# Layer-1 attention: finer interleaving of the query and gate weight streams, with gate, rope and key-preparation steps moved to match

A Trainium2 kernel in Tile, reviewed for correctness before it was run.

## The reference

~~~python
import jax, jax.numpy as jnp
from jax import lax
import numpy as np
D_MODEL = 2048
BATCH = 1
SEQ = 256
DEPTH = 2
GRID_W = 64
CTX_LEN = 256
N_MIXERS = 3
EXPAND = 2
D_BRANCH = EXPAND * D_MODEL
FNET_GROUPS = 16
FNET_GROUP_DIM = D_BRANCH // FNET_GROUPS
ATTN_HEAD_DIM = 64
ATTN_Q_HEADS = D_BRANCH // ATTN_HEAD_DIM
ATTN_KV_HEADS = 8
ATTN_GROUP = ATTN_Q_HEADS // ATTN_KV_HEADS
WINDOW = 128
ATTN_BLOCK = 128
ROPE_BASE = 10000.0
GMLP_CHUNK = 128
GMLP_GROUPS = 16
GMLP_GROUP_DIM = D_BRANCH // GMLP_GROUPS
EPS = 1e-6
NEG_INF = -1e30
kernel_name = 'hybrid_fnet_swa_gmlp_prefix_dit'
def _rmsnorm(x, g):
    x32 = x.astype(jnp.float32)
    y = x32 * lax.rsqrt(jnp.mean(x32 * x32, axis=-1, keepdims=True) + EPS)
    return (y * g.astype(jnp.float32)).astype(x.dtype)
def _layernorm(x, g, b):
    x32 = x.astype(jnp.float32)
    mu = jnp.mean(x32, axis=-1, keepdims=True)
    var = jnp.mean(jnp.square(x32 - mu), axis=-1, keepdims=True)
    y = (x32 - mu) * lax.rsqrt(var + EPS)
    return (y * g.astype(jnp.float32) + b.astype(jnp.float32)).astype(x.dtype)
def _rope_half(xp, pos):
    nf = xp.shape[-1] // 2
    inv = ROPE_BASE ** (-jnp.arange(nf, dtype=jnp.float32) / nf)
    ang = pos[:, None] * inv[None, :]
    cos = jnp.cos(ang)[None, :, None, :]
    sin = jnp.sin(ang)[None, :, None, :]
    x1, x2 = xp[..., :nf], xp[..., nf:]
    return jnp.concatenate([x1 * cos - x2 * sin, x1 * sin + x2 * cos], axis=-1)
def _axial_rope(x, rows, cols):
    half = x.shape[-1] // 2
    x32 = x.astype(jnp.float32)
    out = jnp.concatenate([_rope_half(x32[..., :half], rows), _rope_half(x32[..., half:], cols)], axis=-1)
    return out.astype(x.dtype)
def _fourier_branch(h, w_in, w_mix):
    b, n, _ = h.shape
    u, z = jnp.split(h @ w_in, 2, axis=-1)
    ug = u.reshape(b, n, FNET_GROUPS, FNET_GROUP_DIM).astype(jnp.float32)
    f = jnp.fft.fft2(ug, axes=(1, 3), norm='ortho').real.astype(h.dtype)
    f = jnp.einsum('bngc,gcd->bngd', f, w_mix).reshape(b, n, D_BRANCH)
    return f * jax.nn.silu(z)
def _gmlp_branch(h, w_in, w_s, b_s, ln_g, ln_b):
    b, n, _ = h.shape
    uv, z = jnp.split(h @ w_in, [2 * D_BRANCH], axis=-1)
    u, v = jnp.split(jax.nn.gelu(uv), 2, axis=-1)
    v = _layernorm(v, ln_g, ln_b)
    vc = v.reshape(b, n // GMLP_CHUNK, GMLP_CHUNK, GMLP_GROUPS, GMLP_GROUP_DIM)
    s = jnp.einsum('gst,bktgc->bksgc', w_s, vc) + b_s.T[:, :, None]
    return u * s.reshape(b, n, D_BRANCH) * jax.nn.silu(z)
def _attend_with_sink(q, k, v, sink, mask=None):
    s = jnp.einsum('bqhgd,bkhd->bhgqk', q, k).astype(jnp.float32) * (ATTN_HEAD_DIM ** -0.5)
    if mask is not None:
        s = jnp.where(mask, s, NEG_INF)
    sk = jnp.broadcast_to(sink.astype(jnp.float32)[None, :, :, None, None], s.shape[:-1] + (1,))
    p = jax.nn.softmax(jnp.concatenate([s, sk], axis=-1), axis=-1)[..., :-1]
    return jnp.einsum('bhgqk,bkhd->bqhgd', p.astype(v.dtype), v)
def _attention_branch(h, hc, w_in, sink, rows, cols, need_ctx):
    b, n, _ = h.shape
    lc = hc.shape[1]
    kvw = ATTN_KV_HEADS * ATTN_HEAD_DIM
    q, k, v, z = jnp.split(h @ w_in, [D_BRANCH, D_BRANCH + kvw, D_BRANCH + 2 * kvw], axis=-1)
    kc, vc = jnp.split(hc @ w_in[:, D_BRANCH:D_BRANCH + 2 * kvw], 2, axis=-1)
    kc = kc.reshape(b, lc, ATTN_KV_HEADS, ATTN_HEAD_DIM)
    vc = vc.reshape(b, lc, ATTN_KV_HEADS, ATTN_HEAD_DIM)
    sink = sink.reshape(ATTN_KV_HEADS, ATTN_GROUP)
    q = _axial_rope(q.reshape(b, n, ATTN_Q_HEADS, ATTN_HEAD_DIM), rows, cols)
    k = _axial_rope(k.reshape(b, n, ATTN_KV_HEADS, ATTN_HEAD_DIM), rows, cols)
    v = v.reshape(b, n, ATTN_KV_HEADS, ATTN_HEAD_DIM)
    nb = n // ATTN_BLOCK
    qb = q.reshape(b, nb, ATTN_BLOCK, ATTN_KV_HEADS, ATTN_GROUP, ATTN_HEAD_DIM)
    def band(t):
        tp = jnp.pad(t, ((0, 0), (ATTN_BLOCK, ATTN_BLOCK), (0, 0), (0, 0)))
        tp = tp.reshape(b, nb + 2, ATTN_BLOCK, ATTN_KV_HEADS, ATTN_HEAD_DIM)
        return jnp.concatenate([tp[:, :-2], tp[:, 1:-1], tp[:, 2:]], axis=2)
    kw, vw = band(k), band(v)
    q_off = jnp.arange(ATTN_BLOCK)
    k_off = jnp.arange(3 * ATTN_BLOCK) - ATTN_BLOCK
    ctx_mask = jnp.ones((ATTN_BLOCK, lc), dtype=bool)
    def block(args):
        qi, ki, vi, blk = args
        qpos = blk * ATTN_BLOCK + q_off
        kpos = blk * ATTN_BLOCK + k_off
        valid = (jnp.abs(qpos[:, None] - kpos[None, :]) <= WINDOW) & ((kpos >= 0) & (kpos < n))[None, :]
        mask = jnp.concatenate([valid, ctx_mask], axis=1)
        keys = jnp.concatenate([ki, kc], axis=1)
        vals = jnp.concatenate([vi, vc], axis=1)
        return _attend_with_sink(qi, keys, vals, sink, mask)
    o = lax.map(block, (jnp.moveaxis(qb, 1, 0), jnp.moveaxis(kw, 1, 0), jnp.moveaxis(vw, 1, 0), jnp.arange(nb)))
    y = jnp.moveaxis(o, 0, 1).reshape(b, n, D_BRANCH) * jax.nn.silu(z)
    if not need_ctx:
        return y, None
    qc = (hc @ w_in[:, :D_BRANCH]).reshape(b, lc, ATTN_KV_HEADS, ATTN_GROUP, ATTN_HEAD_DIM)
    zc = hc @ w_in[:, D_BRANCH + 2 * kvw:]
    oc = _attend_with_sink(qc, kc, vc, sink).reshape(b, lc, D_BRANCH)
    return y, oc * jax.nn.silu(zc)
def setup_inputs(seed: int = 0) -> dict:
    key = jax.random.key(seed)
    ks = jax.random.split(key, 18)
    n_of = [len(range(m, DEPTH, N_MIXERS)) for m in range(N_MIXERS)]
    kvw2 = 2 * ATTN_KV_HEADS * ATTN_HEAD_DIM
    def nrm(k, shape, s):
        return jax.random.normal(k, shape, jnp.float32) * s
    return {
        'x': nrm(ks[0], (BATCH, SEQ, D_MODEL), 1.0),
        'c': nrm(ks[1], (BATCH, D_MODEL), 1.0),
        'ctx': nrm(ks[2], (BATCH, CTX_LEN, D_MODEL), 1.0),
        'c_ctx': nrm(ks[3], (D_MODEL,), 1.0),
        'norm_g': 1.0 + nrm(ks[4], (DEPTH, D_MODEL), 0.02),
        'ada_w': nrm(ks[5], (DEPTH, D_MODEL, 3 * D_MODEL), 0.5 * D_MODEL ** -0.5),
        'ada_b': nrm(ks[6], (DEPTH, 3 * D_MODEL), 0.02),
        'w_out': nrm(ks[7], (DEPTH, D_BRANCH, D_MODEL), D_BRANCH ** -0.5),
        'fnet_w_in': nrm(ks[8], (n_of[0], D_MODEL, 2 * D_BRANCH), D_MODEL ** -0.5),
        'fnet_w_mix': nrm(ks[9], (n_of[0], FNET_GROUPS, FNET_GROUP_DIM, FNET_GROUP_DIM), FNET_GROUP_DIM ** -0.5),
        'attn_w_in': nrm(ks[10], (n_of[1], D_MODEL, 2 * D_BRANCH + kvw2), D_MODEL ** -0.5),
        'attn_sink': nrm(ks[11], (n_of[1], ATTN_Q_HEADS), 0.5),
        'gmlp_w_in': nrm(ks[12], (n_of[2], D_MODEL, 3 * D_BRANCH), D_MODEL ** -0.5),
        'gmlp_w_s': nrm(ks[13], (n_of[2], GMLP_GROUPS, GMLP_CHUNK, GMLP_CHUNK), GMLP_CHUNK ** -0.5),
        'gmlp_b_s': 1.0 + nrm(ks[14], (n_of[2], GMLP_GROUPS, GMLP_CHUNK), 0.02),
        'gmlp_ln_g': 1.0 + nrm(ks[15], (n_of[2], D_BRANCH), 0.02),
        'gmlp_ln_b': nrm(ks[16], (n_of[2], D_BRANCH), 0.02),
        'final_g': 1.0 + nrm(ks[17], (D_MODEL,), 0.02),
    }
def reference(x, c, ctx, c_ctx, norm_g, ada_w, ada_b, w_out, fnet_w_in, fnet_w_mix, attn_w_in, attn_sink,
              gmlp_w_in, gmlp_w_s, gmlp_b_s, gmlp_ln_g, gmlp_ln_b, final_g):
    n = x.shape[1]
    ROWS = n // GRID_W
    rows = jnp.repeat(jnp.arange(ROWS, dtype=jnp.float32), GRID_W)
    cols = jnp.tile(jnp.arange(GRID_W, dtype=jnp.float32), ROWS)
    xc = ctx
    for i in range(DEPTH):
        kind, j = i % N_MIXERS, i // N_MIXERS
        need_ctx = i < DEPTH - 1
        shift, scale, gate = jnp.split((jax.nn.silu(c) @ ada_w[i] + ada_b[i])[:, None, :], 3, axis=-1)
        h = _rmsnorm(x, norm_g[i]) * (1 + scale) + shift
        hc = None
        if need_ctx or kind == 1:
            shift_c, scale_c, gate_c = jnp.split(jax.nn.silu(c_ctx) @ ada_w[i] + ada_b[i], 3)
            hc = _rmsnorm(xc, norm_g[i]) * (1 + scale_c) + shift_c
        if kind == 0:
            y = _fourier_branch(h, fnet_w_in[j], fnet_w_mix[j])
            yc = _fourier_branch(hc, fnet_w_in[j], fnet_w_mix[j]) if need_ctx else None
        elif kind == 1:
            y, yc = _attention_branch(h, hc, attn_w_in[j], attn_sink[j], rows, cols, need_ctx)
        else:
            y = _gmlp_branch(h, gmlp_w_in[j], gmlp_w_s[j], gmlp_b_s[j], gmlp_ln_g[j], gmlp_ln_b[j])
            yc = (_gmlp_branch(hc, gmlp_w_in[j], gmlp_w_s[j], gmlp_b_s[j], gmlp_ln_g[j], gmlp_ln_b[j])
                  if need_ctx else None)
        x = x + gate * (y @ w_out[i])
        if need_ctx:
            xc = xc + gate_c * (yc @ w_out[i])
    return _rmsnorm(x, final_g)
_drawn_inputs = setup_inputs
def setup_inputs(seed=0):
    import zlib
    import numpy as np
    out = dict(_drawn_inputs(seed))
    spreads = {}
    factors = {'ctx': 4.084, 'norm_g': 8.0, 'ada_b': 4.499, 'attn_sink': 8.0, 'final_g': 2.823}
    for name, (base, spread) in spreads.items():
        noise = np.random.default_rng([zlib.crc32(name.encode()), seed]).standard_normal(out[name].shape)
        drawn = base * np.exp(spread * noise) if base else spread * noise
        out[name] = __import__('jax').numpy.asarray(drawn.astype(out[name].dtype))
    for name, factor in factors.items():
        out[name] = (out[name] * factor).astype(out[name].dtype)
    return out
~~~

## The kernel before

This version passed the check below.

Parts that the change does not touch are left out, as marked.

~~~python
from contextlib import ExitStack, contextmanager, nullcontext
import numpy as np
import concourse.bass as bass
import concourse.tile as tile
from concourse import mybir
from concourse._compat import with_exitstack
from concourse.masks import make_identity
F32 = mybir.dt.float32
F32R = mybir.dt.float32r
F16 = mybir.dt.float16
AF = mybir.ActivationFunctionType
ALU = mybir.AluOpType
AX = mybir.AxisListType
P = 128
D = 2048
KT = D // P
DB = 4096
NB = DB // P
N = 256
G = 16
GD = 256
EPS = 1e-6
PS = 32768.0
# ... lines 24 to 26 left out
def tile_dit(ctx: ExitStack, tc: tile.TileContext, a: dict, out: bass.AP):
    nc = tc.nc
    V, S, PE, GP = nc.vector, nc.scalar, nc.tensor, nc.gpsimd
    const = ctx.enter_context(tc.tile_pool(name="const", bufs=1))
    rawp = ctx.enter_context(tc.tile_pool(name="raw", bufs=3))
    wsp = ctx.enter_context(tc.tile_pool(name="ws", bufs=6))
    actp = ctx.enter_context(tc.tile_pool(name="act", bufs=33))
    pp = ctx.enter_context(tc.tile_pool(name="ps", bufs=8, space=bass.MemoryType.PSUM))
    dram = ctx.enter_context(tc.tile_pool(name="dram", bufs=1, space=bass.MemoryType.DRAM))
    sp_engine = mybir.EngineType.SP
    def psum():
        return pp.tile([P, 512], F32, tag="ps", name="ps")
    def raw(src, q=None):
        t = rawp.tile([P, D], F32, tag="raw", name="raw")
# ... lines 41 to 44 left out
    def act(dt=F32):
        return actp.tile([P, 512], dt, tag="act", name="act")
    def cload(name, shape, q=None, pool=const):
        t = pool.tile(shape, F32, tag=name, name=name)
# ... lines 49 to 54 left out
    def half_split(t, i):
        h = wsp.tile([P, 1024], F32R, tag="ws", name="wh")
        l = wsp.tile([P, 1024], F32R, tag="ws", name="wl")
        split(h, l, t[:, i * 1024 : (i + 1) * 1024])
        return h, l
    def tiny(dt=F32, n=1, tag="tn"):
        return adap.tile([P, n], dt, tag=tag, name="tn", bufs=12 if tag == "tn" else 3)
    def squares(t, c):
        for i in range(2):
            junk = actp.tile([P, 1024], BF16, tag="act", name="sq")
# ... lines 65 to 108 left out
    def split16(t, i, up):
        w = wsp.tile([P, 2, 1024], F16, tag="ws", name="wf")
# ... lines 111 to 120 left out
    def rsqrt(pool, src, w, tag, ahead=None, high=None):
        v = pool.tile([P, w], F32, tag=tag + "v", name=tag + "v")
        t = pool.tile([P, w], F32, tag=tag + "s", name=tag + "s")
        r = pool.tile([P, w], F32, tag=tag + "r", name=tag + "r")
# ... lines 125 to 136 left out
    ident = const.tile([P, P], F32, name="ident")
    make_identity(nc, ident)
    ones = const.tile([P, 1], F32, name="ones")
    GP.memset(ones, 1.0)
    mhalf, pow_end = const.tile([P, 4], F32, name="mhalf"), [None]
# ... lines 142 to 147 left out
    gs0 = const.tile([P, KT, 2], F32, name="gs0")
    sh0 = const.tile([P, KT, 2], F32, name="sh0")
    gt0 = const.tile([P, KT, 2], F32, name="gt0")
    gs1 = const.tile([P, KT, 2], F32, name="gs1")
    sh1 = const.tile([P, KT, 2], F32, name="sh1")
    gt1 = const.tile([P, KT, 1], F32, name="gt1")
# ... lines 154 to 160 left out
    def fold_uh(v, g, kh):
        m = wsp.tile([P, 8, 127], F32, tag="ws", name="wm")
        fold_end[0] = V.tensor_tensor(m, v[:, :, 0, :], v[:, :, 1, :], op=ALU.subtract).ins
        if g < 2:
            t = wsp.tile([P, 8, 127], F32, tag="ws", name="wp")
            V.tensor_tensor(t, v[:, :, 0, :], v[:, :, 1, :], op=ALU.add)
            return t, m
        if kh == 0 and g > 2:
            V.tensor_tensor(v[:, :, 0, :], v[:, :, 0, :], v[:, :, 1, :], op=ALU.add)
        else:
# ... lines 171 to 173 left out
    def split_part(nm, t):
        l = wfp.tile([P, 8, 127], F32R, tag="wf", name=f"w{nm}l")
        h = wfp.tile([P, 8, 127], F32R, tag="wf", name=f"w{nm}h")
# ... lines 177 to 181 left out
    adap = lay0.enter_context(tc.tile_pool(name="ada", bufs=1))
    r_bc = adap.tile([P, 512], F32, name="r_bc")
    c32 = adap.tile([P, KT, 32], F32, name="c32")
    onesb = adap.tile([P, P], BF16, name="onesb")
    GP.memset(onesb, 1.0)
    nrm = adap.tile([P, 42], F32, name="nrm")
# ... lines 188 to 193 left out
    sx = sta.enter_context(tc.tile_pool(name="sx", reuse_waits="tile", bufs=1))
    with tc.tile_pool(name="st", reuse_waits="tile", bufs=1, side="right") as st:
        xn = [sx.tile([P, D], F32, name=f"xn{t}") for t in range(4)]
        for t in range(4):
            nc.sync.dma_start(xn[t], a["x2"][t * P : (t + 1) * P, :])
        ss = st.tile([P, 4], F32, name="ss")
        rr = st.tile([P, 4], F32, name="rr")
        f0 = st.tile([P, KT, 2], F32, name="f0")
        sh16 = st.tile([P, KT, 2], F32, name="sh16")
        dump = st.tile([P, D], F32, tag="raw2", name="dump", bufs=2)
        sxd = std.enter_context(tc.tile_pool(name="sxd", reuse_waits="tile", bufs=1, side="right"))
        dm = sxd.tile([P, 2, N], F32, name="dm")
        nc.scalar.dma_start(dm, a["dmat"])
        dh = sxd.tile([P, 4, N], F32R, name="dh")
        dl = sxd.tile([P, 4, N], F32R, name="dl")
# ... lines 209 to 215 left out
        def raw_st(src, until, slots=7, kind=None):
            slot = min([r for r in ring[:slots] if kind in (None, r[0])], key=lambda r: r[1])
            slot[1] = until
            if slot[0] == "raw":
                return raw(src)
            t = (st if slot[0] == "raw2" else sxd).tile([P, D], F32, tag=slot[0], name=slot[0], bufs=2)
# ... lines 222 to 240 left out
        def ada_rows():
            rows = st.tile([P, 512], F32, tag="rows", name="rows")
# ... lines 243 to 266 left out
        def x_split(nb, ss_=(0, 1)):
            for s in ss_:
                hl = [wsp.tile([P, 1024], F32R, tag="ws", name=n_) for n_ in ("xh", "xl")]
# ... lines 270 to 308 left out
        def u_step(g, nm, k):
            c0, c1 = dict(m=(128, 256), p=(0, 130))[nm]
            if k == 0:
                if nm == "m" and g < 2:
                    if not both:
                        both.append(psum())
# ... lines 315 to 319 left out
            h, l = hx[k]
            return mm3(ou[g][nm], wh[:, k % 8, :], wl[:, k % 8, :], h[:, :, c0:c1], l[:, :, c0:c1], k == 0 and (g, nm) != (1, "m"), k == KT - 1 and (g, nm) != (0, "m"))
        def sp_step(k):
            if k == 0:
# ... lines 324 to 343 left out
        def opening_step(p):
# ... lines 345 to 376 left out
            if us_:
                for k in us_:
                    dft_unit(k, (1,))
                    evac_dft(k)
            elif p > 6 and fl[1]:
                fill_pe(fl[1])
            for k in range(8):
                if k // 4 * 4 + 2 == p:
                    scale_hx(k)
            if p % 4 == 0 and p:
                fix_f0(p // 4 - 1)
        uload = {4: (0, 0), 6: (1, 0), 7: (0, 1)}
# ... lines 389 to 392 left out
        wfp = us.enter_context(tc.tile_pool(name="wfp", reuse_waits="tile", bufs=8))
# ... lines 394 to 404 left out
        ua = us.enter_context(tc.tile_pool(name="ua", reuse_waits="tile", bufs=2))
        m_end = [None] * 3
        def load_m(g):
            m = ua.tile([P, 2, GD], F32, tag="m", name="m", bufs=1)
            nc.scalar.dma_start(m, a["wm"][g])
            mt = wsp.tile([P, 2, GD], F32, tag="ws", name="mt")
            lr = ua.tile([P, 2, GD], F32R, tag="ml", name="ml")
            mh = ua.tile([P, 2, GD], F32R, tag="mh", name="mh")
# ... lines 413 to 424 left out
            pqh = ua.tile([P, 512], F32R, tag="pqh", name="pqh")
            pql = ua.tile([P, 512], F32R, tag="pql", name="pql")
            split(pqh, pql, o)
            sp = ua.tile([96, GD], F32R, tag="sp", name="sp")
# ... lines 429 to 431 left out
        cst = ua.tile([P, 4, P], F32, name="cst", bufs=1)
        nc.scalar.dma_start(cst, a["cst"])
        ch = ua.tile([P, 4, P], F32R, name="ch", bufs=1)
        cl = ua.tile([P, 4, P], F32R, name="cl", bufs=1)
        mk = cload("mk", [96, G], nc.scalar, adap)
        wsr = wsp.tile([P, 512], F32, tag="ws", name="wsr")
# ... lines 438 to 450 left out
        spw = wsp.tile([P, 1024], F32R, tag="ws", name="spw")
# ... lines 452 to 484 left out
        def split_ws(nm, t):
            l = wsp.tile([P, 8, 127], F32R, tag="ws", name=f"w{nm}l")
            h = wsp.tile([P, 8, 127], F32R, tag="ws", name=f"w{nm}h")
            split(h, l, t)
            return h, l
        def fold_2(kh, nm):
# ... lines 491 to 494 left out
            m = wsp.tile([P, 8, 127], F32, tag="ws", name="wm")
# ... lines 496 to 538 left out
    fd = [dram.tile([P, 512], F32, name=f"fd{b}") for b in range(NB)]
    up = us.enter_context(tc.tile_pool(name="up", reuse_waits="tile", bufs=2))
# ... lines 541 to 546 left out
    asp = up.tile([96, 2, 130], F32R, name="asp", bufs=1)
    ea = adap.tile([P, 1], F32, name="ea")
    def h_bound(gs, sh, short=True):
        m = adap.tile([P, 2], F32, name="hm")
# ... lines 551 to 560 left out
    for g in range(G):
        for j in {13: (8, 9), 14: (10, 11)}.get(g, (g - 5,) if 5 <= g < 13 else ()):
            t = up.tile([P, 1024], F32, name="pz", tag="pz", bufs=1)
# ... lines 564 to 598 left out
        if g == 0:
            am = []
            for i in range(2):
                mh = up.tile([P, 2, P], F32R, name=f"mh{i}", bufs=1)
                ml = up.tile([P, 2, P], F32R, name=f"ml{i}", bufs=1)
# ... lines 604 to 649 left out
        ph = up.tile([127, 2, 130], F32R, tag="aph", name="aph")
        pl = up.tile([127, 2, 130], F32R, tag="apl", name="apl")
        split(ph, pl, oa["p"])
        evacs.append((last_cast[0], last_sub[0]))
        def mix(g=g, mh=mh, ml=ml, ph=ph, pl=pl, pqh=pqh, pql=pql, sp=sp):
            for db in range(2):
# ... lines 656 to 664 left out
                gsb = up.tile([P, 2, P], F32, tag="gsb", name="gsb")
                S.copy(gsb, gv)
                ft = up.tile([P, 2, N], F32, tag="ft", name="ft")
# ... lines 668 to 683 left out
    def ada_jobs():
        for pieces in ((0,), (1, 2, 3)):
            for kh in range(2):
                cb = adap.tile([P, 2, 1024], F32, tag="cb", name="cb")
                with tc.issue_after(hs_end[2]):
                    nc.gpsimd.dma_start(cb, a["crow"][:, kh].broadcast_to([P, 2, 1024]))
                with tc.issue_after(hs_end[1]):
                    S.activation(cb, cb, AF.Silu)
                order = [(i, fg) for i in pieces for fg in range(8)]
                if kh == 1 and len(pieces) == 3:
                    thirds = [(3, fg) for fg in range(8)]
                    order = order[:4] + [o for pair in zip(order[4:12], thirds) for o in pair] + order[12:16]
                if True:
                    for i, fg in order:
                        for f in range(2):
                            q = slice(f * 1024, f * 1024 + 1024)
                            if f == 0:
                                wf = adat.tile([P, 1024], F32, tag="zr", name="zr", bufs=2)
                                nc.sync.dma_start(wf, a["adw"][i, kh, fg][:, q])
                            else:
                                wf = wsp.tile([P, 1024], F32, tag="ws", name="wa")
                                nc.gpsimd.dma_start(wf, a["adw"][i, kh, fg][:, q])
                            for s in range(2 if i < 3 else 1):
                                V.tensor_tensor_reduce(junk if s == 0 and i < 3 else wf, wf, cb[:, s], 1.0, 0.0, ALU.mult, ALU.add, acc[:, i, kh, fg * 2 + f, s : s + 1])
                        if kh == 1 and fg == 7:
                            ada_done(i)
                        yield
# ... lines 711 to 714 left out
    adat = lay0.enter_context(tc.tile_pool(name="adat", bufs=1))
    junk = adat.tile([P, 1024], F32, name="junk")
    acc = adat.tile([P, 4, 2, KT, 2], F32, name="acc")
    scn = adat.tile([P, 108], F32, name="scn")
# ... lines 719 to 763 left out
    with tc.tile_pool(name="yp", reuse_waits="tile", bufs=32) as ypool:
        ys = []
        for b in range(NB):
            y = ypool.tile([P, 512], F32, tag="y", name="y")
# ... lines 768 to 770 left out
        def make_hs(k):
            xt = act()
            hs_end[2] = nc.gpsimd.dma_start(xt, a["xT"][:, k, :]).ins
            hl = actp.tile([P, 1024], F16, tag="act", name="act")
# ... lines 775 to 784 left out
        def y_split0(i):
            for j in range(2):
                k = i % 16 * 2 + j
                if k < 28:
                    if i < 16:
                        t = (ypool if k > 1 else actp).tile([P, 1024], F16, tag="y" if k > 1 else "act", name="y")
# ... lines 791 to 799 left out
        if True:
# ... lines 801 to 841 left out
            for b in range(4, NB):
# ... lines 843 to 852 left out
                for k in range(KT):
                    if k == 1 and b + 1 < NB:
                        with tc.issue_after(r):
                            sc[b + 1] = weight_scale(sb[b + 1], ea)
# ... lines 857 to 896 left out
        hbd = dram.tile([P, 2], F32, name="hbd")
# ... lines 898 to 921 left out
        for i in range(32):
# ... lines 923 to 957 left out
            for j, b in [(j, b) for b in range(8) for j in range(2)] if edge else [(j, b) for j in range(2) for b in range(8)]:
                q = slice(b * P, (b + 1) * P)
                last = i == 31 and (j, b) == (1, 7)
                if last:
                    sums.append(psum())
# ... lines 963 to 965 left out
                with tc.issue_after(st_end[0]) if last else nullcontext():
                    e = mm3(o[b], w[j][0][:, q], w[j][1][:, q], *yy[i, j], kg + j == 0, kg * 2 + j == NB - 1)
                if kg == 15 and j == 1:
                    evac0(sw * 8 + b, o[b])
    V.tensor_reduce(yq[:, 16:17], scn[:, 4:22], axis=AX.X, op=ALU.add)
    fine = yq[:, 31:32].bitcast(I32)
    x1d = dram.tile([2, P, D], F32, name="x1d")
    gated = dram.tile([1, D], F32, name="gated")
    kd = dram.tile([2, 4, P, 512], F32, name="kd")
# ... lines 975 to 984 left out
    ssum = [const.tile([P, 4], F32, name=f"ssum{i}") for i in range(2)]
    for d, b in zip(ssum, sums):
        V.tensor_reduce(d, b.rearrange("p (i t c) -> p t i c", i=2, t=4)[:, :, :, 0], axis=AX.X, op=ALU.add)
    r4h = const.tile([P, 4], F32R, name="r4h")
    r4l = const.tile([P, 4], F32R, name="r4l")
# ... lines 990 to 992 left out
    with tc.issue_after(st_end[0]):
        o = psum()
        PE.transpose(o[0:KT, 0:P], gt1.rearrange("p k s -> p (k s)"), ident)
        gr = const.tile([KT, P], F32, name="gr")
# ... lines 997 to 1002 left out
    for t in range(4):
        for i, rp in enumerate((r4h, r4l)):
            bc_end = PE.matmul(r_ps[t // 2][:, t % 2 * P : (t % 2 + 1) * P], rp[:, t : t + 1].broadcast_to([P, P]), identr, start=i == 0 and t % 2 == 0, stop=i == 1 and t % 2 == 1).ins
    with tc.issue_after(bc_end):
        x1_turn(1, 2)
    lay0.close()
    l1c = ctx.enter_context(tc.tile_pool(name="l1c", reuse_waits="tile", bufs=1))
# ... lines 1010 to 1012 left out
    nsink = l1c.tile([P, 64], F32, name="nsink")
    V.tensor_scalar(nsink, sink, -1.0, None, op0=ALU.mult)
    V.tensor_scalar(sink, sink, -float(np.log(PS)), None, op0=ALU.add)
    def roped(dst, src, tb, pool, tag="rt", eng=V, tab=rope):
        t2 = pool.tile([P, 512], F32, tag=tag, name="rt")
# ... lines 1018 to 1025 left out
    with tc.tile_pool(name="h1", reuse_waits="tile", bufs=12) as h1p:
        hz, zx = [], []
        v01, vs = [], []
        dsc = h1p.tile([P, 8], F32, name="dsc", bufs=1)
        ksc = h1p.tile([P, 7], F32, name="ksc", bufs=1)
        kx, ku, hdn = (ksc[:, c : c + 1] for c in (4, 5, 6))
        sqs1 = h1p.tile([P, 8, 2], F32, name="sqs1", bufs=1)
        ident16 = h1p.tile([P, P], F16, name="ident16", bufs=1)
        S.copy(ident16, ident)
        kT = []
        with tc.tile_pool(name="kvp", reuse_waits="tile", bufs=2) as kvp:
            ends = []
            oner = kvp.tile([P, P], F32R, name="oner", bufs=1)
            S.activation(oner, ident, AF.Identity, bias=1.0, scale=0.0)
            for k in range(KT):
                if k % 2 == 0:
                    zx.append(h1p.tile([P, 1024], F16, tag="h1", name="hzx"))
                z2 = zx[k // 2][:, k % 2 * 512 : k % 2 * 512 + 512], kvp.tile([P, 512], F16, tag="hz", name="hz", bufs=16)
                t = kvp.tile([P, 512], F32, tag="ht", name="ht")
# ... lines 1045 to 1061 left out
            scn = kvp.tile([P, 27], F32, name="scn", bufs=1)
# ... lines 1063 to 1069 left out
            def loads2(n):
                for j in [next(scans1) for _ in range(n)]:
                    t = kvp.tile([P, 1024], F32, tag="pz", name="pz", bufs=4)
# ... lines 1073 to 1131 left out
            dn = [actp.tile([P, 4, 2, 64], F32, tag="act", name="dn") for _ in range(2)]
            for i in range(2):
                V.tensor_scalar(dn[i].bitcast(I32), ex[:, i * N : (i + 1) * N].rearrange("p (h d) -> p h d", d=64).unsqueeze(2).broadcast_to([P, 4, 2, 64]), 23, None, op0=ALU.logical_shift_left)
            for tb in range(4):
                t = vs[tb][0]
                va = actp.tile([P, 8, P], F16, tag="act", name="v")
# ... lines 1138 to 1142 left out
        def layer1_f32(sl):
            xt = [sl.tile([P, D], F32, name=f"xt{tb}") for tb in range(2)]
            hT = sl.tile([P, KT, N], F32, name="hT")
            yT = sl.tile([P, NB, N], F32, name="yT")
            kv = [sl.tile([P, 4, 512], F32, name=f"kv{i}") for i in range(2)]
            tab = sl.tile([P, 2, 2, 64], F32, name="tab")
            s1 = sl.tile([P, 2], F32, name="s1")
            sm = sl.tile([P, 3], F32, name="sm", bufs=2)
# ... lines 1151 to 1154 left out
            for tb in range(2):
                nc.sync.dma_start(xt[tb], x1d[tb])
                n = rawp.tile([P, D], F32, tag="raw", name="raw")
# ... lines 1158 to 1163 left out
            def head(h, r, q, kT, v, oo):
                pT = wsp.tile([P, 4, N], F32, tag="ws", name="pT")
                for tb in range(2):
                    o = psum()
                    PE.matmul(o, q[r, tb * P : (tb + 1) * P], kT[r, :], start=True, stop=True)
                    m = sl.tile([P, 3], F32, tag="sm", name="m", bufs=2)
# ... lines 1170 to 1182 left out
            for hk in range(8):
# ... lines 1184 to 1189 left out
                qT = wsp.tile([P, 4, N], F32, tag="ws", name="qT")
# ... lines 1191 to 1197 left out
                two = actp.tile([P, 4, 2, 64], F32, tag="act", name="two")
# ... lines 1199 to 1219 left out
            for nm, kn, c0, cn in (("wo1a", 4, 0, 1), ("wo1b", 2, 512, 2), ("wo1c", 4, 1536, 1)):
                o = [[psum() for _ in range(cn)] for _ in range(2)]
                for kg in range(NB // kn):
                    w = wsp.tile([P, 1024], F32, tag="ws", name="w"), wsp.tile([P, 1024], F32, tag="ws", name="w")
# ... lines 1224 to 1237 left out
            for tb in range(2):
                n = rawp.tile([P, D], F32, tag="raw", name="raw")
# ... lines 1240 to 1245 left out
        with tc.tile_pool(name="at", reuse_waits="tile", bufs=2) as at:
# ... lines 1247 to 1253 left out
            def y_split(k):
                t = act(F32R) if k < 8 else (h1p if k < 28 else fin[0]).tile([P, 512], F32R, tag="h1" if k < 28 else "ys", name="ys", bufs=12 if k < 28 else 4)
# ... lines 1256 to 1275 left out
            def y_half(j):
                t = fin[0].tile([P, 1024], F16, tag="yf", name="yf", bufs=12)
# ... lines 1278 to 1283 left out
            def w_scaled(t, i):
                h, l = (wsp.tile([P, 1024], F32R, tag="ws", name=n_) for n_ in ("wh", "wl"))
# ... lines 1286 to 1289 left out
            def o1_step(k, os_, wh, wl):
                while len(yh) <= min(k + 4, NB - 1) and (len(yh) < 28 or fin):
                    y_split(len(yh))
                for tb in range(2):
# ... lines 1294 to 1308 left out
            def prep_kk(hk):
                kkh = at.tile([P, 512], F16, tag="kkh", name="kkh")
                kkl = at.tile([P, 512], F16, tag="kkl", name="kkl")
# ... lines 1312 to 1318 left out
            def q_squares(hk, oq):
                sq = at.tile([P, 2, 3], F32, tag="sq", name="sq")
                qt = at.tile([P, 8, 2, P], F16, tag="qt", name="qt")
                qq[hk] = qt, sq[:, :, 2]
                qw[hk] = oq, sq, [act(), act()]
                for tb in range(2):
                    S.activation(act(), oq[tb], AF.Square, scale=dnk, accum_out=sqs1[:, hk, tb : tb + 1])
            def q_scale(hk):
                x, up, sc = (qw[hk][1][:, :, c] for c in range(3))
                V.tensor_scalar(x, sqs1[:, hk], 2.0**-70, None, op0=ALU.max)
                V.tensor_scalar(x.bitcast(I32), x.bitcast(I32), 24, 23, op0=ALU.logical_shift_right, op1=ALU.logical_shift_left)
                V.tensor_scalar(up.bitcast(I32), x.bitcast(I32), -1.0, 204.0 * 2**23, op0=ALU.mult, op1=ALU.add)
                V.tensor_scalar(sc.bitcast(I32), x.bitcast(I32), kx.bitcast(I32), -30.0 * 2**23 - 2.0**31, op0=ALU.add, op1=ALU.add)
            def q_rope(hk, tb):
                roped(qw[hk][2][tb], qw[hk][0][tb], tb, actp, "act")
            def q_parts(hk, tb):
                qt, qr, up = qq[hk][0], qw[hk][2][tb], qw[hk][1][:, tb, 1:2]
                f = actp.tile([P, 1024], F16, tag="act", name="fq")
                S.activation(f[:, 0:512], qr, AF.Copy, scale=up)
                V.scalar_tensor_tensor(f[:, 512:1024], qr, up, f[:, 0:512], op0=ALU.mult, op1=ALU.subtract)
                if hk:
                    nc.sync.dma_start_transpose(qt[:, :, tb, :], f)
                else:
                    pe_turn(qt, f, tb)
            def pe_turn(ft, f, tb):
                o = pp.tile([P, 8, P], F16, tag="ps", name="ps")
                for j in range(8):
                    pe_last[0] = PE.transpose(o[:, j, :], f[:, j * P : (j + 1) * P], ident16).ins
                return (S.copy if tb == 0 else V.tensor_copy)(ft[:, :, tb, :], o).ins
            pe_last, chain = [None], {}
            @contextmanager
            def in_order():
                traced = nc.cur_bb.bb.instructions
                n = len(traced)
                yield
                for i in traced[n:]:
                    if i.engine in (last_cast[0].engine, last_sub[0].engine, sp_engine):
                        if i.engine in chain:
                            tc.add_manual_dep(i, chain[i.engine], mybir.DependencyInfo(mybir.DependencyClass.NoSync, mybir.DependencyReason.DATA), reason="issue_after")
                        chain[i.engine] = i.name
            order = [("q", 0)]
            for hk in range(8):
                if hk < 7:
                    order.append(("q", hk + 1))
                order += [("z", b) for b in range(hk * 4, hk * 4 + 4)]
            srcs = [(kind, n, i) for kind, n in order for i in range(4 if kind == "q" else 1)]
            ulist = [(kind, n, i * 2 + j) for kind, n, i in srcs for j in range(2)] + [("o", n, 0) for n in range(14)]
            wq_, rt, wt, oq_, oz_ = {}, {}, {}, {}, {}
            def load(r):
                if r < len(srcs):
                    kind, n, i = srcs[r]
                    rt[r] = raw(a["wq"][n, i] if kind == "q" else a["wz1"][n])
                elif r < len(srcs) + 7:
                    rt[r] = raw(a["wo1a"][r - len(srcs)])
            def wtile(j, w, dt):
                if j % 4 == 3:
                    return at.tile([P, w], dt, tag="wx", name="wx", bufs=2)
                return wsp.tile([P, w], dt, tag="ws", name="wf")
            def cast(r):
                if r < len(srcs):
                    h, l = wtile(r, D, F16), wtile(r, D, F16)
                    last_cast[0] = S.activation(h, rt[r], AF.Copy, scale=upk).ins
                    wt[r] = h, l
            def sub(r):
                if r < len(srcs):
                    h, l = wt[r]
                    last_sub[0] = V.scalar_tensor_tensor(l, rt[r], upk, h, op0=ALU.mult, op1=ALU.subtract).ins
                    load(r + 3)
            def o_split(u):
                n = ulist[u][1]
                h, l = (wtile(n, 1024, F32R) for _ in range(2))
                split(h, l, rt[len(srcs) + n // 2][:, n % 2 * 1024 : n % 2 * 1024 + 1024])
                wt["o", n] = h, l
                if n % 2:
                    load(len(srcs) + n // 2 + 3)
            def emit_unit(p):
                if p >= len(ulist):
                    return
                kind, n, i = ulist[p]
                with tc.issue_after(pe_last[0]) if pe_last[0] else nullcontext():
                    if kind == "o":
                        if n == 0:
                            oA.extend([psum(), psum()])
                        h, l = wt.pop(("o", n))
                        for j in range(2):
                            pe_last[0] = o1_step(n * 2 + j, oA, *(t[:, j * 512 : (j + 1) * 512] for t in (h, l)))
                        return
                    h, l = (t[:, p % 2 * 1024 : p % 2 * 1024 + 1024] for t in wt[p // 2])
                    if kind == "q":
                        if i == 0:
                            oq_[n] = [psum(), psum()]
                        for j in range(2):
                            k = i * 2 + j
                            q = slice(j * 512, (j + 1) * 512)
                            for tb in range(2):
                                t = hz[k][0]
                                pe_last[0] = mm3(oq_[n][tb], t[:, tb * P : (tb + 1) * P], t[:, N + tb * P : N + (tb + 1) * P], h[:, q], l[:, q], k == 0, k == KT - 1)
                    else:
                        if (n % 2, i) == (0, 0):
                            oz_[n // 2] = psum()
                        o = oz_[n // 2][:, n % 2 * N : n % 2 * N + N]
                        for k in range(i * 8, i * 8 + 8):
                            q = slice((k % 8) * P, (k % 8 + 1) * P)
                            t = hz[k][0]
                            pe_last[0] = mm3(o, h[:, q], l[:, q], t[:, 0:N], t[:, N : 2 * N], k == 0, k == KT - 1)
            def gate(m):
                th = at.tile([P, 512], F32, tag="th", name="th", bufs=2)
                S.activation(th, oz_[m], AF.Tanh, scale=hdn)
                V.scalar_tensor_tensor(th, th, 1.0, oz_.pop(m), op0=ALU.add, op1=ALU.mult)
                szs[m] = th
            def emit_y(m):
                y1.append(act())
                V.scalar_tensor_tensor(y1[m], obs.pop(m), dsc[:, m // 2 : m // 2 + 1], szs.pop(m), op0=ALU.mult, op1=ALU.mult)
            def stage_s(b):
                hk, j = b // 4, b % 4
                kkh, kkl = kk[hk]
                qt, sc = qq[hk]
                pt = {}
                mx, sm, es = (at.tile([P, 2, 2], F32, tag=n_, name=n_) for n_ in ("mx", "sm", "es"))
                so = {}
                for tb in range(2):
                    for hh in range(2):
                        so[hh, tb] = psum()
                    for n, (jj, kx_) in enumerate(((j, kkh), (4 + j, kkh), (j, kkl))):
                        for hh in range(2):
                            r = slice(hh * 64, hh * 64 + 64)
                            pe_last[0] = PE.matmul(so[hh, tb], qt[r, jj, tb, :], kx_[r, :], start=n == 0, stop=n == 2).ins
                    for hh in range(2):
                        o = so[hh, tb]
                        V.tensor_tensor_reduce(o, o, mask[:, tb, :], sc[:, tb : tb + 1], nsink[:, 2 * b + hh : 2 * b + hh + 1], ALU.add, ALU.min, mx[:, hh, tb : tb + 1])
                for tb in range(2):
                    for hh in range(2):
                        pt[hh, tb] = at.tile([P, 512], F32, tag="p", name="p", bufs=4)
                        S.activation(pt[hh, tb], so[hh, tb], AF.Exp, bias=mx[:, hh, tb : tb + 1], scale=-1.0, accum_out=sm[:, hh, tb : tb + 1])
                for hh in range(2):
                    S.activation(es[:, hh], mx[:, hh], AF.Exp, bias=sink[:, 2 * b + hh : 2 * b + hh + 1])
                yield
                V.scalar_tensor_tensor(sm, sm, 1.0 / PS, es, op0=ALU.mult, op1=ALU.add)
                V.reciprocal(sm, sm)
                yield
                ft = [at.tile([P, 8, 2, P], F16, tag="ft", name="ft", bufs=4) for _ in range(2)]
                fs = {}
                for tb in range(2):
                    for hh in range(2):
                        if b < 31:
                            f = at.tile([P, 1024], F16, tag="f", name="f", bufs=4)
                        else:
                            f = actp.tile([P, 1024], F16, tag="act", name="f")
# ... lines 1467 to 1473 left out
            def stage_o(blk, pair):
                hk = blk // 4
                if blk % 2 == 0:
                    obs[blk // 2] = psum()
                oo = obs[blk // 2][:, blk % 2 * N : blk % 2 * N + N]
                steps = [(kb, c, j) for kb in range(4) for c, j in ((0, kb), (64, kb), (0, 4 + kb))]
                for n, (kb, c, j) in enumerate(steps):
                    for hh, ft in enumerate(pair):
                        pe_last[0] = PE.matmul(oo[hh * 64 : hh * 64 + 64, :], v01[kb][:, hk, c : c + 64], ft[:, j, :, :].rearrange("p t q -> p (t q)"), start=n == 0, stop=n == len(steps) - 1).ins
            qw = {}
            for r in range(3):
                load(r)
            for r in range(6):
                cast(r)
                sub(r)
                emit_unit(r * 2)
                if r == 1:
                    for hp in range(4):
                        k_turn(hp)
                if r == 2:
                    for half in range(2):
                        d_turn(half)
                    with tc.issue_after(last_cast[0]):
                        prep_kk(0)
                emit_unit(r * 2 + 1)
                if r == 3:
                    q_squares(0, oq_[0])
                    q_rope(0, 0)
                    q_scale(0)
                    q_rope(0, 1)
            for tb in range(2):
                q_parts(0, tb)
            for r in (6, 7):
                cast(r)
                sub(r)
            cast(8)
            pts = {}
            for b in range(33):
                p = 12 + 4 * b
                hk = b // 4
                with in_order():
                    if b % 4 in (2, 3) and b < 32:
                        gate(hk * 2 + b % 4 - 2)
                    if b == 31:
                        out_scale()
                    if b < 32:
                        with tc.issue_after(pe_last[0]):
                            st_ = stage_s(b)
                            next(st_)
                    if b % 2 and b > 2:
                        emit_y((b - 3) // 2)
                    if b % 4 == 3 and hk < 7:
                        q_parts(hk + 1, 1)
                    if b < 32:
                        next(st_)
                    while len(yh) < {27: 6, 28: 12, 29: 16, 30: 20, 31: 28}.get(b, 0):
                        y_split(len(yh))
                    if p + 4 < 128:
                        sub(p // 2 + 2)
                    elif p + 4 < len(ulist):
                        o_split(p + 4)
                    if b < 32:
                        pts[b] = next(st_)
                    if p + 4 < 128:
                        cast(p // 2 + 3)
                        sub(p // 2 + 3)
                        cast(p // 2 + 4)
                    else:
                        for u in range(p + 5, min(p + 8, len(ulist))):
                            o_split(u)
                    if b % 4 == 1 and hk < 7:
                        q_squares(hk + 1, oq_[hk + 1])
                        q_rope(hk + 1, 0)
                        q_scale(hk + 1)
                    if b % 4 == 2 and hk < 7:
                        q_rope(hk + 1, 1)
                        q_parts(hk + 1, 0)
                        prep_kk(hk + 1)
                    if b % 2 and 4 < b < 28:
                        y_sums(min((b - 3) // 2, 12))
                    for u in range(4 if b < 32 else 1):
                        emit_unit(p + u)
                    if b:
                        ft, fs = pts.pop(b - 1)
                        if fs:
                            with tc.issue_after(pe_last[0]):
                                for (hh, tb), f in fs.items():
                                    turned[tb] = pe_turn(ft[hh], f, tb)
                            emit_unit(p + 1)
                        with tc.issue_after(pe_last[0]):
                            stage_o(b - 1, ft)
                    if b == 32:
                        emit_y(15)
            kg1[0] = 14
        with tc.tile_pool(name="fin", reuse_waits="tile", bufs=1) as fp:
            fin.append(fp)
            gbc = fp.tile([P, D], F32, name="gbc")
            nc.gpsimd.dma_start(gbc, gated.broadcast_to([P, D]))
            x2 = [[], []]
            def x2_load(c):
                for tb in range(2):
                    x2[tb].append(act())
                    nc.gpsimd.dma_start(x2[tb][c], x1d[tb, :, c * 512 : (c + 1) * 512])
            x2_load(0)
            fg = fp.tile([P, D], F32, name="fg")
            nc.gpsimd.dma_start(fg, a["fg"].broadcast_to([P, D]))
            ss = fp.tile([P, 9], F32, name="ss")
            sum_end = [None]
            def evac(tb, cb, o, c0=0, c1=512, col=None, square=True):
                col = tb * 4 + cb if col is None else col
                q, qx = slice(cb * 512 + c0, cb * 512 + c1), slice(c0, c1)
                t, x = act()[:, 0 : c1 - c0], x2[tb][cb][:, qx]
                V.tensor_tensor(t, o[:, qx], gbc[:, q], op=ALU.mult)
                sum_end[0] = V.tensor_tensor(x, x, t, op=ALU.add).ins
                if square:
# ... lines 1589 to 1605 left out
            def check():
                m = fp.tile([P, 64], F32, name="wm")
                c = fp.tile([P, 4], F32, name="ck")
                for i, d in enumerate(smp):
                    S.activation(d, d, AF.Square)
                    V.tensor_reduce(m[:, i * 32 : i * 32 + 32], d.rearrange("p (n c) -> p n c", c=16), axis=AX.X, op=ALU.add)
# ... lines 1612 to 1649 left out
            def finish(tb):
                s2, v, t2, r = (fp.tile([P, 1], F32, tag=n_, name=n_, bufs=2) for n_ in ("s2", "fv", "ft", "fr"))
# ... lines 1652 to 1661 left out
                wide = rawp.tile([P, D], F32, tag="raw", name="wide")
                for c, c0, c1 in ((2, 0, 256), (0, 0, 512), (2, 256, 512), (3, 0, 512), (1, 0, 512)):
# ... lines 1664 to 1674 left out
                    else:
                        S.activation(t, t, AF.Copy, scale=r)
                    (nc.scalar if tb and c == 1 else nc.sync).dma_start(out[tb * P : (tb + 1) * P, q], t)
            held = []
            for kg in range(8):
# ... lines 1680 to 1684 left out
                else:
                    w = []
                    for i in range(2):
                        if kg * 2 + i < 13:
                            for j in range(2):
# ... lines 1690 to 1697 left out
                                hl = actp.tile([P, 1024], F16, tag="act", name="wf")
# ... lines 1699 to 1724 left out
    with tc.If(rv == 0), tc.tile_pool(name="sl", bufs=1) as sl:
# ... lines 1726 to 1803 left out
_OUT = (N, D)
def kernel(**inputs):
# ... lines 1806 to 1810 left out
    aps = {k: nc.dram_tensor(f"in_{k}", v.shape, F32, kind="ExternalInput").ap() for k, v in arrays.items()}
    out = nc.dram_tensor("out_0", _OUT, F32, kind="ExternalOutput").ap()
# ... lines 1813 to 1817 left out
~~~

## The change

The attention loop streams 64 weight sources through load, cast, subtract and matmul units. The change alternates two query sources with two gate sources instead of running four of each, so that a gate bank finishes in every second trip. A `zend` map records the trip in which each gate pair completes, and the gate activation follows one trip later. Query squares and both rope halves move to trip 2 of each head group, both `q_parts` calls to trip 3 and `prep_kk` to trip 1, and the gate buffer gets a third slot.

~~~diff
--- before.py
+++ after.py
@@ -1355,14 +1355,14 @@
                     if i.engine in (last_cast[0].engine, last_sub[0].engine, sp_engine):
                         if i.engine in chain:
                             tc.add_manual_dep(i, chain[i.engine], mybir.DependencyInfo(mybir.DependencyClass.NoSync, mybir.DependencyReason.DATA), reason="issue_after")
                         chain[i.engine] = i.name
-            order = [("q", 0)]
+            srcs = [("q", 0, i) for i in range(4)]
             for hk in range(8):
-                if hk < 7:
-                    order.append(("q", hk + 1))
-                order += [("z", b) for b in range(hk * 4, hk * 4 + 4)]
-            srcs = [(kind, n, i) for kind, n in order for i in range(4 if kind == "q" else 1)]
+                for j in range(2):
+                    srcs += [("q", hk + 1, j * 2 + i) for i in range(2) if hk < 7]
+                    srcs += [("z", hk * 4 + j * 2 + i, 0) for i in range(2)]
+            zend = {(r * 2 + 1 - 12) // 4: n // 2 for r, (kind, n, _) in enumerate(srcs) if kind == "z" and n % 2}
             ulist = [(kind, n, i * 2 + j) for kind, n, i in srcs for j in range(2)] + [("o", n, 0) for n in range(14)]
             wq_, rt, wt, oq_, oz_ = {}, {}, {}, {}, {}
             def load(r):
                 if r < len(srcs):
@@ -1421,9 +1421,9 @@
                             q = slice((k % 8) * P, (k % 8 + 1) * P)
                             t = hz[k][0]
                             pe_last[0] = mm3(o, h[:, q], l[:, q], t[:, 0:N], t[:, N : 2 * N], k == 0, k == KT - 1)
             def gate(m):
-                th = at.tile([P, 512], F32, tag="th", name="th", bufs=2)
+                th = at.tile([P, 512], F32, tag="th", name="th", bufs=3)
                 S.activation(th, oz_[m], AF.Tanh, scale=hdn)
                 V.scalar_tensor_tensor(th, th, 1.0, oz_.pop(m), op0=ALU.add, op1=ALU.mult)
                 szs[m] = th
             def emit_y(m):
@@ -1511,10 +1511,10 @@
             for b in range(33):
                 p = 12 + 4 * b
                 hk = b // 4
                 with in_order():
-                    if b % 4 in (2, 3) and b < 32:
-                        gate(hk * 2 + b % 4 - 2)
+                    if b - 1 in zend:
+                        gate(zend[b - 1])
                     if b == 31:
                         out_scale()
                     if b < 32:
                         with tc.issue_after(pe_last[0]):
@@ -1522,8 +1522,9 @@
                             next(st_)
                     if b % 2 and b > 2:
                         emit_y((b - 3) // 2)
                     if b % 4 == 3 and hk < 7:
+                        q_parts(hk + 1, 0)
                         q_parts(hk + 1, 1)
                     if b < 32:
                         next(st_)
                     while len(yh) < {27: 6, 28: 12, 29: 16, 30: 20, 31: 28}.get(b, 0):
@@ -1540,15 +1541,14 @@
                         cast(p // 2 + 4)
                     else:
                         for u in range(p + 5, min(p + 8, len(ulist))):
                             o_split(u)
-                    if b % 4 == 1 and hk < 7:
+                    if b % 4 == 2 and hk < 7:
                         q_squares(hk + 1, oq_[hk + 1])
                         q_rope(hk + 1, 0)
                         q_scale(hk + 1)
-                    if b % 4 == 2 and hk < 7:
                         q_rope(hk + 1, 1)
-                        q_parts(hk + 1, 0)
+                    if b % 4 == 1 and hk < 7:
                         prep_kk(hk + 1)
                     if b % 2 and 4 < b < 28:
                         y_sums(min((b - 3) // 2, 12))
                     for u in range(4 if b < 32 else 1):
~~~

## The check

The check is the build for the chip, then a run in the instruction-level simulator with its race detector on. The run must end, and the outputs must be finite and agree with the reference within bounds. The ways it can end:

A. it passes
B. a data race: two accesses to the same memory (SBUF, PSUM or DRAM) that nothing orders, a PSUM bank conflict among them
C. a semaphore race: a wait that different increments can meet, or an increment or clear that is not ordered with a wait and can change what the wait sees
D. deadlock or hang: instructions wait on each other for ever, whether the build finds the cycle, the simulator stops, or the run times out
E. NaN or inf turns up in an output or on the way
F. wrong values: finite, but they differ from the reference by more than the check allows
G. a read of memory that was never written or still holds another tile's data, or an access out of bounds
H. the build refuses the kernel: no space, an operand or instruction that the hardware rules do not allow, or a check of the builder such as low-precision accumulation
I. the chip stops the program with an error

## The review, before the run

**Source order.** `srcs` still holds 4 + 7·8 + 4 = 64 entries. For hk < 7, with base r = 4 + 8hk, the order is q q z z q q z z. For hk = 7 it is z z z z. Each `("q", n, i)` keeps i in 0..3 ascending, so `ulist` gives units 0..7, and `k == 0` and `k == KT - 1` still bracket the accumulation. `emit_unit` reads `wt[p // 2]`, which follows r and not the kind. The `ws`/`wx` rotation and the raw-load schedule are therefore unchanged.

**`zend`.** Trip b emits units 12+4b..15+4b.
- z(4hk+1) sits at r = 7+8hk, giving key 4hk and m = 2hk.
- z(4hk+3) sits at r = 11+8hk, giving key 4hk+2 and m = 2hk+1.
- For hk = 7, r = 61 and 63 give keys 27 and 28 with m = 14 and 15.

There are sixteen distinct keys. Each `gate(m)` runs one trip after its last matmul: b = 2m+1 for m < 14, then b = 28 and 29.

**`emit_y`.** `emit_y(m)` runs at b = 2m+3 and `emit_y(15)` at b = 32. `szs[m]` exists in every case.

**`th` slots.** In steady state two are live. At b = 29, `gate(15)` comes before `emit_y(13)`, so th13, th14 and th15 are live together. That is three, and `bufs=3` is exactly enough. Two would have deadlocked under `in_order`.

**Query banks.** `oq_[hk+1]` is allocated at b = 4hk−1 and finished at 4hk+1. At 4hk+2 `q_squares` and both `q_rope` calls read it. The next pair is allocated at 4hk+3, after those reads.

**PSUM count in program order.** At `stage_s` the live banks are four `so`, two `oq_`, one `obs` and no `oz_`, which is 7 of 8. At b = 4hk+3 there are 5 before the new `oq_` pair. From b = 29, `oA` takes two banks while both gate banks are already freed, giving 7. This is no tighter than before. The interrupted q accumulation stays in its own two banks, so a z matmul with start set cannot clear its written-bits.

**`qt` and `sq`.** Both use two slots. `qt(hk+1)` reuses the slot of `qt(hk-1)`, last read at b = 4hk−1. Both transposes are issued at 4hk+3, before `stage_s(4hk+4)`. They sit on the SP stream in order, and Tile supplies the waits.

**`prep_kk` one trip earlier.** `prep_kk(0)` already ran before `q_squares(0)`, so it needs nothing from `qw`. The `kkh`/`kkl` slot it takes was last read by `stage_s(4hk-1)`.

**`act` slots.** The two rope results now both last into trip 4hk+3. At b = 27 the visible count is 13 y tiles, 2 rope results, 2 `f`, 4 v tiles and 6 splits, about 27 of 33. The rope and `f` readers precede `y_split` in program order, so no wait cycle forms.

**Cycles.** ACT, DVE and SP are chained in trace order. Every new wait, such as `gate` on the previous trip's units or the transposes on `f`, points backwards in that order.

**SBUF.** The third `th` slot adds 2 KiB per partition, and this is the place that deserves the least trust because some allocations are hidden.
- raw 24, ws 24 and act 66 make 114 KiB.
- `h1` is about 24.4 KiB.
- `at` is about 58.3 KiB with the new slot.
- Mask, rope table and sinks are about 5.5 KiB, if the mask is `[P, 2, 512]` fp32.
- const is about 2 to 3.5 KiB; the layer-0 `yp` phase, which also has to fit, leaves it no more.

The total is about 205 KiB. The Trainium skill's SBUF page gives about 208 KiB usable, so it should fit with a small margin.

**Numerics.** The products, scales and accumulation order within each bank are unchanged.

A 0.84, B 0.02, C 0.01, D 0.05, E 0.005, F 0.02, G 0.01, H 0.04, I 0.005

Forecast: A.

## The result

The version passed the check.

## An earlier try

An earlier version of this change deadlocked:

~~~text
DeadlockException: Deadlock detected!
Tile th_16241 (needed by I-16242, InstActivation from kernel.py::1426) is waiting for a slot of tag 'th' (without tag= or offset=, a tile's tag is its name) of pool 'at' (bufs=2); all of that tag's slots are held by th_15809, th_16026.
Tile ps_16381 (needed by I-16382, InstMatmult from kernel.py::1482) is waiting for a slot of tag 'ps' (without tag= or offset=, a tile's tag is its name) of pool 'ps' (bufs=8); all of that tag's slots are held by ps_16001, ps_16120, ps_16247, ps_16248, ps_16257, ps_16258, ps_16331, ps_16332.
If the tiles on a line above must be live at the same time, raise bufs= for their tag or give some of them another tag.
  line 1813, in kernel: with tile.TileContext(nc, schedule_with_timeline_sim=True) as tc:
~~~

From that version to this one:

~~~diff
--- before.py
+++ after.py
@@ -1416,19 +1416,19 @@
                     else:
                         if (n % 2, i) == (0, 0):
                             oz_[n // 2] = psum()
                         o = oz_[n // 2][:, n % 2 * N : n % 2 * N + N]
                         for k in range(i * 8, i * 8 + 8):
                             q = slice((k % 8) * P, (k % 8 + 1) * P)
                             t = hz[k][0]
                             pe_last[0] = mm3(o, h[:, q], l[:, q], t[:, 0:N], t[:, N : 2 * N], k == 0, k == KT - 1)
             def gate(m):
-                th = at.tile([P, 512], F32, tag="th", name="th", bufs=2)
+                th = at.tile([P, 512], F32, tag="th", name="th", bufs=3)
                 S.activation(th, oz_[m], AF.Tanh, scale=hdn)
                 V.scalar_tensor_tensor(th, th, 1.0, oz_.pop(m), op0=ALU.add, op1=ALU.mult)
                 szs[m] = th
             def emit_y(m):
                 y1.append(act())
                 V.scalar_tensor_tensor(y1[m], obs.pop(m), dsc[:, m // 2 : m // 2 + 1], szs.pop(m), op0=ALU.mult, op1=ALU.mult)
             def stage_s(b):
                 hk, j = b // 4, b % 4
                 kkh, kkl = kk[hk]
~~~

## Which parts matter

Each of these was run through the same check:

- the change without its part at lines 1425 to 1425 (from `th = at.tile([P, 512], F32, tag="th", name="th", bufs=2)`) of the kernel before: deadlocked ("DeadlockException: Deadlock detected! / Tile th_16241 (needed by I-16242, InstActivation from kernel.py::1426) is waiting for a slot of tag 'th' (without tag= or offset=, a tile's tag is its name) of pool 'at' (bufs=2); all of that tag's slots are held by th_15809, th_16026. / Tile ps_16381 (needed by I-16382, InstMatmult from kernel.py::1482) is waiting for a slot of tag 'ps' (without tag= or offset=, a tile's tag is its name) of pool 'ps' (bufs=8); all of that tag's slots are held by ps_16001, ps_16120, ps_16247, ps_16248, ps_16257, ps_16258, ps_16331,")
- the change without its part at lines 1515 to 1516 (from `if b % 4 in (2, 3) and b < 32:`) of the kernel before: passed the check

## Why

**The order of sources.** `srcs` keeps 64 entries, and loads, casts and `wt[p // 2]` go by position, so the weight slots rotate as before. `("q", hk + 1, 0..1)` sits at r = 4+8hk and 5+8hk, which are the units of trip 4hk−1 (the prologue for hk = 0). `("q", hk + 1, 2..3)` falls in trip 4hk+1. `z(4hk)` and `z(4hk+1)` fall in trip 4hk, and the next pair in trip 4hk+2 (trips 27 and 28 for hk = 7).

**The query banks.** The accumulation of `oq_[hk + 1]` now pauses while a gate pair runs. Each `psum()` tile is a whole bank, so the gate matmul with `k == 0` starts a group in another bank. Inside a gate bank the two halves still run one after the other.

`q_squares` moved to `b % 4 == 2`. Left at `b % 4 == 1`, it would be traced before that trip's `emit_unit` calls, which hold half of K, and would read a partial sum (not run).

**The gate slots.** `zend` puts `gate(m)` in trip 2m+1 for m < 14, then `gate(14)` in trip 28 and `gate(15)` in trip 29. `emit_y(m)` for m < 15 stays in trip 2m+3. Up to trip 28 at most two `th` tiles are live.

In trip 29 `gate(15)` stands first, and `emit_y((b - 3) // 2)`, the last reader of th13, stands after it. The tiles of m = 13, 14 and 15 are then live together, so `bufs=3` is exactly enough.

**What two slots do.** The earlier try differs from this version only in `bufs`, and the run without that part gave the same message. By the count above, the only trip that needs a third slot is 29. So `th_16241` is the tile of m = 15, and `th_15809` and `th_16026` are those of 13 and 14.

In code order `gate(15)` is the waiter and `emit_y(13)`, which would free a holder, comes later. `in_order()` chains the Vector work, so `emit_y(13)` cannot pass the `scalar_tensor_tensor` of `gate(15)`. That op needs the activation, which has no slot.

**The PSUM line of the message.** It follows from the first. `ps_16381` is the bank that `stage_o(28)` asks for at the end of trip 29. By order of creation the eight holders fit `obs[13]`, `oz_[15]`, the four `so` tiles of trip 29 and the two of `oA`. `obs[13]` waits for `emit_y(13)`, `oz_[15]` for the stuck gate, and the `so` tiles for Exp activations chained behind it on ScalarE. More banks would not have freed the `th` slot.

**The gate's place.** The run with the old test `if b % 4 in (2, 3) and b < 32:`, three slots and the new source order passed. So the new placement is not needed for the check. The old one gates the even banks and bank 15 later: counted in program order, PSUM reaches 8 of 8 at `stage_s` of trips 4hk+1 (hk from 1 to 6) and of trip 30, against 7 with `zend`. By count, two `th` slots would do with the old placement (not run).

**The other moves.** `prep_kk(hk + 1)` takes a slot last read by `stage_s(4hk-1)`, two trips before. Both `q_parts` calls in trip 4hk+3 follow both ropes of trip 4hk+2 and precede `stage_s(4hk+4)`.

**Not settled.** None of these other moves was run alone. The build shows that the third `th` slot fits in SBUF, but not by how much. No run shows whether the new order is faster.

## On a chip

No chip run is shown. The Trainium skill's "ScalarE: Activation LUTs" page gives measured `exp` errors of up to 165 ULP, and nothing shown says that the simulator models the tables' errors, so accuracy on a chip stays open. Any gain in time from the finer interleaving is open too.

## The review in hindsight

The review was right, and the deciding step was the lifetime count for `th`: "At b = 29, `gate(15)` comes before `emit_y(13)`, so th13, th14 and th15 are live together." It did not stop at the steady state of two. It followed the irregular end, where three gates fall in consecutive trips (27 to 29) while `emit_y` still comes in every second one. Its sentence "Two would have deadlocked under `in_order`" is what both runs with two slots show.

Its mapping of `zend` and its PSUM count of 7 of 8 hold when counted again, and the holders in the deadlock message fit its list of banks once `oz_[15]`, which the stuck gate still held, is added.

The SBUF total of about 205 KiB rested partly on estimates of hidden allocations. The review said so and named it the place of least trust. The pass shows that the kernel fits; it does not confirm the figure.

## What to carry to other kernels

When a change moves a producer earlier and leaves its consumer in place, count live tiles of the tag again on every trip, the irregular last ones included. A steady-state count of two hid a peak of three here.
Where instructions are chained in trace order, check whether the new tile is asked for before or after the instruction that frees the old one; raising `bufs` by one was enough here.
When a deadlock message lists several tags, place the waiters in code order and look for the line that explains the others.
